# A change to a kernel

A Trainium2 kernel in raw Bass. Each change is traced through the code before it is run; then its result is given, and at the end why.

## The inputs

From the reference program:

~~~python
D_MODEL = 1024
BATCH = 1
SEQ = 512
DEPTH = 2
DEC_BATCH = 8
DEC_SEQ = 16
PAST_LEN = 256
CHUNK = 64
N_HEADS = 8
N_KV_HEADS = 2
HEAD_DIM = 64
GQA_GROUP = N_HEADS // N_KV_HEADS
ATT_WIDTH = N_HEADS * HEAD_DIM
KV_WIDTH = N_KV_HEADS * HEAD_DIM
IDX_HEADS = 8
IDX_DIM = 32
TOPK_MAX = 256
Q_BLOCK = 128
SGU_GROUPS = 4
SGU_CHUNK = 128
SGU_WIDTH = 512
SGU_GDIM = SGU_WIDTH // SGU_GROUPS
N_GROUPS = 4
EXP_PER_GROUP = 8
EXP_TOPK = 2
EXP_HIDDEN = 128
ROPE_THETA = 10000.0
EPS = 1e-6
IN_SPLITS = (ATT_WIDTH, KV_WIDTH, KV_WIDTH, IDX_HEADS * IDX_DIM, IDX_DIM, IDX_HEADS, SGU_WIDTH, SGU_WIDTH, D_MODEL, D_MODEL)
IN_OFFSETS = tuple(int(o) for o in np.cumsum(IN_SPLITS)[:-1])
IN_COLS = int(sum(IN_SPLITS))
kernel_name = 'hybrid_dsa_sgu_hmoe_stream_step'
_drawn_inputs = setup_inputs
def setup_inputs(seed: int = 0) -> dict:
    key = jax.random.key(seed)
    ks = jax.random.split(key, 23)
    def nrm(k, shape, scale):
        return scale * jax.random.normal(k, shape, jnp.float32)
    L, D = DEPTH, D_MODEL
    return {
        'x_prompt': nrm(ks[0], (BATCH, SEQ, D), 1.0),
        'x_sample': nrm(ks[1], (DEC_BATCH, DEC_SEQ, D), 1.0),
        'cache_k': nrm(ks[2], (L, DEC_BATCH, PAST_LEN, N_KV_HEADS, HEAD_DIM), 1.0),
        'cache_v': nrm(ks[3], (L, DEC_BATCH, PAST_LEN, N_KV_HEADS, HEAD_DIM), 1.0),
        'cache_kidx': nrm(ks[4], (L, DEC_BATCH, PAST_LEN, IDX_DIM), 1.0),
        'norm1': 1.0 + nrm(ks[5], (L, D), 0.02),
        'w_in': nrm(ks[6], (L, D, IN_COLS), D ** -0.5),
        'sgu_ln_g': 1.0 + nrm(ks[7], (L, SGU_WIDTH), 0.02),
        'sgu_ln_b': nrm(ks[8], (L, SGU_WIDTH), 0.02),
        'sgu_w': nrm(ks[9], (L, SGU_GROUPS, SGU_CHUNK, SGU_CHUNK), SGU_CHUNK ** -0.5),
        'sgu_b': 1.0 + nrm(ks[10], (L, SGU_GROUPS, SGU_CHUNK), 0.1),
        'w_pa': nrm(ks[11], (L, ATT_WIDTH, D), ATT_WIDTH ** -0.5),
        'w_pb': nrm(ks[12], (L, SGU_WIDTH, D), SGU_WIDTH ** -0.5),
        'w_out': nrm(ks[13], (L, D, D), D ** -0.5),
        'norm2': 1.0 + nrm(ks[14], (L, D), 0.02),
        'w_rg': nrm(ks[15], (L, D, N_GROUPS), D ** -0.5),
        'b_rg': nrm(ks[16], (L, N_GROUPS), 0.01),
        'w_re': nrm(ks[17], (L, D, N_GROUPS * EXP_PER_GROUP), D ** -0.5),
        'b_re': nrm(ks[18], (L, N_GROUPS * EXP_PER_GROUP), 0.01),
        'w_eg': nrm(ks[19], (L, N_GROUPS, EXP_PER_GROUP, D, EXP_HIDDEN), D ** -0.5),
        'w_eu': nrm(ks[20], (L, N_GROUPS, EXP_PER_GROUP, D, EXP_HIDDEN), D ** -0.5),
        'w_ed': nrm(ks[21], (L, N_GROUPS, EXP_PER_GROUP, EXP_HIDDEN, D), EXP_HIDDEN ** -0.5),
        'final_norm': 1.0 + nrm(ks[22], (D,), 0.02),
    }
def setup_inputs(seed=0):
    import zlib
    import numpy as np
    out = dict(_drawn_inputs(seed))
    spreads = {}
    factors = {'sgu_ln_b': 2.982, 'b_rg': 2.946, 'final_norm': 2.816}
    for name, (base, spread) in spreads.items():
        noise = np.random.default_rng([zlib.crc32(name.encode()), seed]).standard_normal(out[name].shape)
        drawn = base * np.exp(spread * noise) if base else spread * noise
        out[name] = jnp.asarray(drawn.astype(out[name].dtype))
    for name, factor in factors.items():
        out[name] = (out[name] * factor).astype(out[name].dtype)
    return out
~~~

## The kernel

This version passes the check below. Parts that the changes do not touch are left out, as marked.

~~~python
from contextlib import ExitStack
import numpy as np
import concourse.bass as bass
from concourse import mybir
F32, I32, U32 = mybir.dt.float32, mybir.dt.int32, mybir.dt.uint32
ALU = mybir.AluOpType
ACT = mybir.ActivationFunctionType
AX = mybir.AxisListType
P = 128
DEPTH, D = 2, 1024
SEQ, STREAMS, FRAMES, PAST = 512, 8, 16, 256
PT = SEQ // P
NT = PT + 1
ROWS = NT * P
KD = D // P
HEADS, KV, HD = 8, 2, 64
GQ = HEADS // KV
IH, ID = 8, 32
SG, SW = 4, 512
NG, NE = 4, 8
EXPERTS, HID = NG * NE, 128
# ... lines 22 to 25 left out
QKV_W = 1064
# ... lines 27 to 29 left out
BLK = 512
TOPK_P, TOPK_S = 128, 68
KEYS = [P * (t + 1) for t in range(PT)] + [PAST + FRAMES]
MB_AT = [sum(KEYS[:t]) for t in range(NT)]
MB_W = sum(KEYS)
NEG = -3.3e38
SEL = -3.4e38
# ... lines 37 to 53 stand in the diff
OUTU = (14, 15)
IDX_TILES = (3, 1, 2, 4)
# ... lines 56 to 58 left out
def landed(u):
    return 16 * sum(UNIT_DMAS[v] for v in range(u + 1) if v % SLOTS == u % SLOTS)
# ... lines 61 to 75 left out
def over(ap, n, axis, shape):
    return ap.unsqueeze(axis).broadcast_to(shape)
def build(nc, a, o):
    ctx = ExitStack()
    with ctx:
        def sb(name, shape):
            return ctx.enter_context(nc.sbuf_tensor(name, shape, F32))
        def sem(name):
            return ctx.enter_context(nc.semaphore(name))
# ... lines 85 to 87 left out
        qkv = sb("qkv", [P, NT, QKV_W])
        uv = sb("uv", [P, 2, NT, BLK])
        ring = sb("ring", [P, SLOTS, SLOT_W])
        att = sb("att", [P, GQ, ROWS])
# ... lines 92 to 94 left out
        scr = sb("scr", [P, 2048])
        ident = sb("ident", [P, P])
# ... lines 97 to 100 left out
        own = sb("own", [P, STREAMS])
        gain = sb("gain", [P, DEPTH, 2, KD])
        rbias = sb("rbias", [P, NG + EXPERTS])
# ... lines 104 to 109 stand in the diff
        lrs = stat[:, 28:33]
        half = stat[:, 33:38]
# ... lines 112 to 120 stand in the diff
            "p (s k) -> p s k", s=2)
        sgt_flat = sgt[:, :, :].rearrange("p a b -> p (a b)")
        qis = sgt_flat[:, 0:2048].rearrange("p (s h q) -> p s h q", s=2, h=IH)
# ... lines 124 to 141 left out
        def mbv(at, w):
            return mb[:, at:at + w]
# ... lines 144 to 158 left out
        ids = kt[:, 288:288 + BR + 2 * NT]
        pair_at = mbv(960, 30).rearrange("p (w k t) -> p w k t", w=3, k=2)
# ... lines 161 to 191 stand in the diff
        s_pool = sem("s_pool")
        s_rope = sem("s_rope")
        s_x = [sem(f"s_x{t}") for t in range(NT)]
        s_gain = sem("s_gain")
        s_out = sem("s_out")
        s_fin = sem("s_fin")
        s_squares = sem("s_squares")
        s_roots = sem("s_roots")
        s_fin_x = sem("s_fin_x")
# ... lines 201 to 209 stand in the diff
        names = ("early_psum early_done idx_used_pool weighted ks_rep_done score_done unit_done rows_sent sq_done x_new rs_ready xn_ready "
                 "xt_psum xt_done proj_psum proj_free rope_done rep_done kx_psum kx_done qis_done idx_psum "
                 "idx_relu idx_used qk_psum qk_done s_psum p_raw p_exp p_ready pt_psum pt_done "
                 "pv_done o_psum o_done ks_psum ks_done qts_done ln_stat ln_rs ln_done swm_ready "
# ... lines 214 to 220 stand in the diff
         pv_done, o_psum, o_done, ks_psum, ks_done, qts_done, ln_stat, ln_rs, ln_done, swm_ready,
# ... lines 222 to 239 stand in the diff
            eng.sem_clear(s_go[key])
        def idx_use(m):
# ... lines 242 to 244 left out
        def key_scores(eng, at):
            t = IDX_TILES[at]
            s = score(t)
            for h in range(IH):
                m = IH * at + h
                eng.wait_ge(idx_relu, m + 1)
# ... lines 251 to 262 left out
                eng.wait_ge(used, n)
        @block.sync
        def _(sp):
            for l in range(DEPTH):
                sp.dma_start(gain[:, l, 0, :], a["norm1"][l].rearrange("(p k) -> p k", k=KD)).then_inc(s_gain, 16)
                sp.dma_start(gain[:, l, 1, :], a["norm2"][l].rearrange("(p k) -> p k", k=KD)).then_inc(s_gain, 16)
            for t in range(PT):
                sp.dma_start(x[:, t, :], a["x_prompt"][0, t * P:(t + 1) * P, :]).then_inc(s_x[t], 16)
            sp.dma_start(x[:, PT, :], a["x_sample"].rearrange("b t d -> (b t) d")).then_inc(s_x[PT], 16)
            with sp.Fori(0, DEPTH) as L:
                w_in = a["w_in"][L].rearrange("(p k) c -> p k c", k=KD)
                def load(u, dst, src):
                    sp.dma_start(dst, src).then_inc(slot[u % SLOTS], 16)
                def at(u):
# ... lines 277 to 285 stand in the diff
                        cols(u, KI0, QKV_W - KI0)
                        for h in range(2):
# ... lines 288 to 306 left out
                    elif u in GAU:
                        if u == GAU[1]:
                            sp.wait_ge(mg_done, EARLY)
# ... lines 310 to 312 left out
                    elif u in PABU:
# ... lines 314 to 317 left out
                        for hf in range(2):
                            load(u, at(u)[:, 2048 + 1024 * hf:3072 + 1024 * hf].rearrange("p (j c) -> p j c", j=2),
                                 a["w_pb"][L].rearrange("(j p) c -> p j c", p=P)[:, 2 * hf:2 * hf + 2, c0:c0 + BLK])
                    else:
# ... lines 322 to 364 stand in the diff
                sp.sem_clear(range(layer_sems[0].num, layer_sems[-1].num + 1))
                for key in s_go:
                    sp.sem_inc(s_go[key], 1)
            for t in range(PT):
                sp.wait_ge(s_fin, t + 1)
                sp.dma_start(o[0][0, t * P:(t + 1) * P, :], x[:, t, :]).then_inc(s_out, 16)
            sp.wait_ge(s_fin, NT)
            sp.dma_start(o[1].rearrange("b t d -> (b t) d"), x[:, PT, :]).then_inc(s_out, 16)
            sp.wait_ge(s_out, 16 * NT)
        @block.gpsimd
        def _(pool):
            def power(dst, src, scale, ready, n, out_sem, w=NT):
                pool.wait_ge(ready, n)
                pool.tensor_scalar(dst, src, scale, EPS, ALU.mult, ALU.add).then_inc(s_pool, 1)
# ... lines 379 to 384 left out
            pool.sem_clear(s_pool)
            pool.affine_select(out=ident[:, :], in_=ident[:, :], compare_op=ALU.not_equal, fill=1.0,
# ... lines 387 to 399 stand in the diff
                               base=0, pattern=[[-1, P]], channel_multiplier=1)
            pool.affine_select(out=own[:, :], in_=own[:, :], compare_op=ALU.is_ge, fill=0.0,
# ... lines 402 to 412 left out
            pool.sem_inc(s_const, 1)
            pool.sem_clear(s_pool)
            with pool.Fori(0, DEPTH) as L:
# ... lines 416 to 474 left out
                pool.dma_start(ids, a["ids"]).then_inc(wr_loaded, 16)
# ... lines 476 to 480 left out
                def gather(b, q, landed_sem):
                    pool.tensor_copy(now[0][q], table[:, 0, bass.ds(b, 1)]).then_inc(s_pool, 1)
                    pool.wait_ge(s_pool, 1)
                    pool.sem_clear(s_pool)
                    pool.indirect_dma_start(out=xin[q], out_offset=None, in_=xd,
                                            in_offset=bass.IndirectOffsetOnAxis(ap=now[0][q], axis=0),
                                            bounds_check=ROWS - 1, oob_is_err=False).then_inc(landed_sem, 16)
                def scatter(b, q, z, sent_sem):
                    pool.tensor_copy(now[1][q], table[:, 1, bass.ds(b, 1)]).then_inc(s_pool, 1)
                    pool.wait_ge(s_pool, 1)
                    pool.sem_clear(s_pool)
# ... lines 492 to 522 stand in the diff
        @block.tensor
        def _(pe):
            pe.wait_ge(s_ident, 1)
            idm = ident[:, :]
# ... lines 527 to 537 left out
            with pe.Fori(0, DEPTH) as L:
# ... lines 539 to 727 left out
                for m in range(2):
                    pe.wait_ge(swm_ready, m + 1)
                    if m == 0:
                        src = unit(SU)[:, 0:512]
                    else:
                        src = unit(SU)[:, 1024:1536]
# ... lines 734 to 781 left out
                for n in range(2 * NT):
                    t, hf = divmod(n, 2)
# ... lines 784 to 816 left out
                pe.matmul(banks[5][:, 0:NT * EXPERTS], before, scr[:, P:P + NT * EXPERTS], start=True, stop=True)
# ... lines 818 to 897 stand in the diff
            def squares(t, junk, done):
                act.activation(junk, x[:, t, :], ACT.Square, accum_out=ss[:, t:t + 1]).then_inc(done, 1)
# ... lines 900 to 908 left out
            with act.Fori(0, DEPTH) as L:
# ... lines 910 to 935 left out
                for c in range(4):
                    r = slice(ID * c, ID * c + ID)
                    src = banks[0][r, 0:P].rearrange("p (s q) -> p s q", s=2)[:, :, FRAMES * c:FRAMES * c + FRAMES]
# ... lines 939 to 952 left out
                def stream_keys(g, step):
# ... lines 954 to 958 left out
                    else:
                        for c in range(2):
                            r = slice(HD * c, HD * c + HD)
                            src = banks[7][r, 0:P].rearrange("p (s q) -> p s q", s=4)[:, :, FRAMES * c:FRAMES * c + FRAMES]
# ... lines 963 to 1011 left out
                for n in range(2 * NT):
                    t, hf = divmod(n, 2)
                    act.wait_ge(mt_psum, n + 1)
                    act.activation(xt[:, 4 * hf:4 * hf + 4, t * P:(t + 1) * P],
                                   banks[n % 4][:, :].rearrange("p (k q) -> p k q", k=4), ACT.Copy).then_inc(mt_done, 1)
# ... lines 1017 to 1023 left out
                for m in range(2):
                    act.wait_ge(r_sub, m + 1)
# ... lines 1026 to 1058 stand in the diff
                next_layer(act, "act")
            for t in range(NT):
                act.activation(x[:, t, :], x[:, t, :], ACT.Copy, scale=rs[:, t:t + 1]).then_inc(s_fin_x, 1)
        @block.vector
        def _(dve):
            V = nc.vector
            count = [0]
            def then(ins):
                count[0] += 1
                ins.then_inc(dve_chain, 1)
                dve.wait_ge(dve_chain, count[0])
# ... lines 1070 to 1077 left out
            def rotate(t, c0, heads, d, table):
                h2 = d // 2
                src = qkv[:, t, c0:c0 + heads * d].rearrange("p (h a i) -> p h a i", a=2, i=h2)
# ... lines 1081 to 1091 left out
            def select(tiles):
                last = {t: count[0] for t in tiles}
# ... lines 1094 to 1098 left out
                for r in range(TOPK_P // 8):
                    turn = [(t, score(t), bests[i], TOPK_P if t < PT else TOPK_S) for i, t in enumerate(tiles)]
                    turn = [u for u in turn if 8 * r < u[3]]
# ... lines 1102 to 1124 left out
            def dispatch(L):
# ... lines 1126 to 1130 left out
                V.nop().then_inc(chosen_ready, 1)
# ... lines 1132 to 1142 left out
                for t in range(1, NT):
                    then(V.tensor_tensor(base[:, t, :], base[:, t - 1, :], total[:, t - 1, :], ALU.add))
# ... lines 1145 to 1157 stand in the diff
                    then(V.tensor_tensor(dst[:, step:], src[:, step:], src[:, :EXPERTS - step], ALU.add))
                    src, dst, step = dst, (scan_b if dst is scan_a else scan_a), 2 * step
# ... lines 1160 to 1165 left out
                then(V.tensor_tensor(start_k, start_k, whole_k, ALU.add))
                then(V.scalar_tensor_tensor(pair_at[:, 1, :, :], number_k, -1.0, start_k, ALU.add, ALU.add))
# ... lines 1168 to 1192 stand in the diff
                then(V.tensor_tensor(part, mine, gate.unsqueeze(1).broadcast_to(each), ALU.mult))
                then(V.tensor_reduce(pair_at[:, 2, :, :], part, AX.X, ALU.add))
            dve.wait_ge(s_gain, 32 * DEPTH)
            with dve.Fori(0, DEPTH) as L:
# ... lines 1197 to 1351 left out
                V.tensor_tensor(e8, l8, m8e[:, :, 0:1].broadcast_to([P, NT, NE]), ALU.subtract).then_inc(r_sub, 1)
# ... lines 1353 to 1355 left out
                then(ins)
# ... lines 1357 to 1384 stand in the diff
                        ins = V.scalar_tensor_tensor(x[:, t, :], pairs(t)[:, k, :], pair_at[:, 2, k, t:t + 1], x[:, t, :],
                                                     ALU.mult, ALU.add)
# ... lines 1387 to 1426 left out
~~~

## The check

Each version is built for the chip and then run in the instruction-level simulator with its race detector on. The run must end, and the outputs must be finite and agree with the reference within bounds. A version can fail by a data race, a semaphore race, a deadlock, NaN or inf, wrong values, a read of memory that it has not written, or a refusal by the build. The simulator fills memory that was never written with NaN and refuses most reads of bytes that still belong to an earlier tile.

## Change 1, to the kernel above

~~~diff
--- before.py
+++ after.py
@@ -37,17 +37,25 @@
 OFF = -1e30
 SLOTS = 4
 SLOT_W = KD * BLK
-BR = 96
+BR = 64
 PAIRS = 2 * ROWS
 OVER = (PAIRS - 1) // BR
-TURNS = EXPERTS // SLOTS
-AHEAD = 6
-COLS_T = EXPERTS + OVER
+ALWAYS = 2
+REST = (OVER - ALWAYS + 1) // 2
+PLAIN = EXPERTS // 2
+NB = PLAIN + ALWAYS // 2
+UNITS = EXPERTS + ALWAYS + 2 * REST
+COLS_T = UNITS // 2
+PLACES = 10
+XBUF = 4
+MAGIC = 12582912.0
+BELOW = 0.4921875
 NORM2 = ((0, NT - 2), (NT - 2, NT - 1), (NT - 1, NT))
 YBUF = 2
 AT_TABLE = 1220
 AT_OVER = AT_TABLE + 2 * COLS_T
-AT_WIDE = AT_OVER + OVER + 1 + 2 * SLOTS
+AT_WIDE = AT_OVER + ALWAYS + 2 * REST + 1 + 2 * XBUF
+assert AT_WIDE + 3 * COLS_T <= sum(KEYS)
 NOWHERE = 1e6
 (QU, KU, IU, UU, VU, KCU, VCU, SU) = range(8)
 GAU, GBU, PABU = (8, 11), (9, 12), (10, 13)
@@ -104,6 +112,8 @@
         sbias = sb("sbias", [P, 2, SG])
         corner = sb("corner", [P, SG, FRAMES])
         stat = sb("stat", [P, 92])
+        more = sb("more", [P, 4096])
+        counted = sb("counted", [P, (ALWAYS + 2 * REST) * (EXPERTS + 1)])
         ss, rs = stat[:, 0:5], stat[:, 5:10]
         mx, nmx, den, rden = (stat[:, 60 + PBUF * i:60 + PBUF * (i + 1)] for i in range(4))
         moments = stat[:, 18:28].rearrange("p (t c) -> p t c", c=2)
@@ -112,9 +122,6 @@
         bns = stat[:, 38:44]
         bests = [stat[:, c:c + 8] for c in (44, 76, 84)]
         var_e = stat[:, 52:57]
-        over_sum = stat[0:1, 57:58]
-        over_past = stat[0:1, 58:59].bitcast(I32)
-        over_new = stat[0:1, 59:60]
         qit = att[:, :, :].rearrange("p a b -> p (a b)")[:, 0:1024].rearrange("p (j r) -> p j r", j=2)
         kit = att[:, :, :].rearrange("p a b -> p (a b)")[:, 1024:1536]
         kis = att[:, :, :].rearrange("p a b -> p (a b)")[:, 1536:1536 + 2 * KEYS[PT]].rearrange(
@@ -161,31 +168,41 @@
         number_k, rank_k, whole_k, beyond_k, start_k = (
             mbv(1160 + 10 * i, 10).rearrange("p (k t) -> p k t", k=2) for i in range(5))
         start, need, scan_a, scan_b, size = (mbv(1000 + 32 * i, 32) for i in range(5))
-        table = mbv(AT_TABLE, 2 * COLS_T)[0:BR, :].bitcast(U32).rearrange("p (w b) -> p w b", w=2)
-        over_expert = mbv(AT_OVER, OVER)[0:1, :].bitcast(I32)
-        over_count = mbv(AT_OVER + OVER, 1)[0:1, :].bitcast(I32)
-        now = [[mbv(AT_OVER + OVER + 1 + SLOTS * w + q, 1)[0:BR, :].bitcast(U32) for q in range(SLOTS)] for w in range(2)]
-        wide = mbv(AT_WIDE, 2 * COLS_T)[0:BR, :].rearrange("p (w b) -> p w b", w=2)
-        pads = mbv(AT_WIDE + 2 * COLS_T, COLS_T)[0:BR, :]
+        table = mbv(AT_TABLE, 2 * COLS_T)[:, :].bitcast(U32).rearrange("p (w b) -> p w b", w=2)
+        n_over = ALWAYS + 2 * REST
+        over_expert = mbv(AT_OVER, n_over)[0:1, :].bitcast(I32)
+        over_count = mbv(AT_OVER + n_over, 1)[0:1, :].bitcast(I32)
+        now = [[mbv(AT_OVER + n_over + 1 + XBUF * w + q, 1)[:, :].bitcast(U32) for q in range(XBUF)] for w in range(2)]
+        wide = mbv(AT_WIDE, 2 * COLS_T)[:, :].rearrange("p (w b) -> p w b", w=2)
+        pads = mbv(AT_WIDE + 2 * COLS_T, COLS_T)
         ones = scr[:, 0:P]
         before = scr[:, 1728:1856]
         (chosen, total, base, rank, number) = (
             scr[:, P + 160 * i:P + 160 * (i + 1)].rearrange("p (t e) -> p t e", t=NT) for i in range(5))
         mine, part = (scr[:, P + 160 * i:P + 160 * (i + 2)].rearrange("p (k t e) -> p k t e", k=2, t=NT) for i in (5, 7))
-        onehot = att[:, :, :].rearrange("p a b -> p (a b)")[:, 0:2 * NT * (BR + COLS_T)].rearrange(
-            "p (m c) -> p m c", m=2 * NT)
-        begun = sgt_flat[0:1, 0:OVER * EXPERTS].rearrange("p (b e) -> p b e", e=EXPERTS)
-        begun_count = sgt_flat[0:1, OVER * EXPERTS:OVER * (EXPERTS + 1)]
+        att_flat = att[:, :, :].rearrange("p a b -> p (a b)")
+        onehot = att_flat[:, 0:2 * NT * (BR + UNITS)].rearrange("p (m c) -> p m c", m=2 * NT)
+        assert 2 * NT * (BR + UNITS) <= 1536
+        begun = counted[0:1, 0:n_over * EXPERTS].rearrange("p (b e) -> p b e", e=EXPERTS)
+        begun_count = counted[0:1, n_over * EXPERTS:n_over * (EXPERTS + 1)]
         xt_flat = xt[:, :, :].rearrange("p k r -> p (k r)")
-        xin_t = [xt_flat[:, KD * BR * z:KD * BR * (z + 1)].rearrange("p (k r) -> p k r", k=KD) for z in range(2)]
-        hidden = [xt_flat[:, 2 * KD * BR + BR * z:2 * KD * BR + BR * (z + 1)] for z in range(2)]
-        yout = [scr[0:BR, D * z:D * (z + 1)] for z in range(YBUF)]
-        expert_up = [ring[:, q, 0:2048] for q in range(SLOTS)] + [sgt_flat[:, 512:2560], xt_flat[:, 2048:4096]]
-        expert_down = [ring[:, q, 2048:3072] for q in range(SLOTS)] + [
-            att[:, :, :].rearrange("p a b -> p (a b)")[:, 1536:2560], xt_flat[:, 4096:5120]]
-        assert 2 * NT * (BR + COLS_T) <= 1536 and OVER * (EXPERTS + 1) <= 512 and 2 * (KD + 1) * BR <= 2048
+        xin_t = [xt_flat[:, D * z:D * (z + 1)].rearrange("p (k r) -> p k r", k=KD) for z in range(2)]
+        hidden = [xt_flat[:, 2048 + P * z:2048 + P * (z + 1)] for z in range(2)]
+        hidden_t = [xt_flat[:, 2304 + P * z:2304 + P * (z + 1)] for z in range(2)]
+        yout = [scr[:, D * z:D * (z + 1)] for z in range(YBUF)]
+        ring_flat = ring[:, :, :].rearrange("p u c -> p (u c)")
+        qkv_flat = qkv[:, :, :].rearrange("p t c -> p (t c)")
+        in_ring = [(ring_flat[:, 3072 * i:3072 * i + 2048], ring_flat[:, 3072 * i + 2048:3072 * i + 3072]) for i in range(5)]
+        places = [(more[:, 0:2048], more[:, 2048:3072]),
+                  (qkv_flat[:, 0:2048], qkv_flat[:, 4096:5120]),
+                  (qkv_flat[:, 2048:4096], more[:, 3072:4096]),
+                  in_ring[0], in_ring[1],
+                  (sgt_flat[:, 512:2560], att_flat[:, 1536:2560]),
+                  in_ring[2], in_ring[3], in_ring[4],
+                  (xt_flat[:, 2560:4608], ring_flat[:, 15360:16384])]
+        assert len(places) == PLACES
         xn2 = [uv[:, :, :, :].rearrange("p c t w -> p (c t w)")[:, D * t:D * (t + 1)] for t in range(NT)]
-        xin = [xn2[q][0:BR, :] for q in range(SLOTS)]
+        xin = [xn2[q] for q in range(XBUF)]
         banks = [ctx.enter_context(nc.psum_tensor(f"bank{i}", [P, BLK], F32)) for i in range(8)]
         s_const = sem("s_const")
         s_ident = sem("s_ident")
@@ -201,9 +218,6 @@
         s_go = {e: sem(f"s_go_{e}") for e in ("pe", "act", "dve", "pool")}
         params, ln_loaded, wr_loaded = sem("params"), sem("ln_loaded"), sem("wr_loaded")
         kv_out, sguv_out = sem("kv_out"), sem("sguv_out")
-        x_in = [sem(f"x_in{q}") for q in range(SLOTS)]
-        y_out = [sem(f"y_out{z}") for z in range(YBUF)]
-        x_over, y_over = sem("x_over"), sem("y_over")
         first = sem("arrived")
         arrived = first
         slot = [sem(f"slot{i}") for i in range(SLOTS)]
@@ -214,7 +228,7 @@
                  "sw_psum sw_done sg_psum sg_used sgt_psum sgt_done mg_gate mg_proj mg_sig mg_done "
                  "mt_psum mt_done xo_psum xo_done r_psum r_exp r_sub gu_psum silu_done h_done "
                  "xd_out chosen_ready count_psum experts_known onehot_ready table_psum table_ready "
-                 "xin_psum xin_ready turn over_free over_sent over_w y_ready y_psum dve_chain act_chain").split()
+                 "xin_psum xin_ready ht_psum ht_ready turn x_over y_over over_free over_sent over_w y_ready y_psum dve_chain act_chain").split()
         (early_psum, early_done, idx_used_pool, weighted, ks_rep_done, score_done, unit_done, rows_sent, sq_done, x_new, rs_ready, xn_ready,
          xt_psum, xt_done, proj_psum, proj_free, rope_done, rep_done, kx_psum, kx_done, qis_done, idx_psum,
          idx_relu, idx_used, qk_psum, qk_done, s_psum, p_raw, p_exp, p_ready, pt_psum, pt_done,
@@ -222,18 +236,18 @@
          sw_psum, sw_done, sg_psum, sg_used, sgt_psum, sgt_done, mg_gate, mg_proj, mg_sig, mg_done,
          mt_psum, mt_done, xo_psum, xo_done, r_psum, r_exp, r_sub, gu_psum, silu_done, h_done,
          xd_out, chosen_ready, count_psum, experts_known, onehot_ready, table_psum, table_ready,
-         xin_psum, xin_ready, turn, over_free, over_sent, over_w, y_ready, y_psum, dve_chain, act_chain) = made = [sem(n) for n in names]
+         xin_psum, xin_ready, ht_psum, ht_ready, turn, x_over, y_over, over_free, over_sent, over_w, y_ready, y_psum, dve_chain, act_chain) = made = [sem(n) for n in names]
         combine_in = [sem(f"combine_in{t}") for t in range(NT)]
-        extra = [sem(f"extra{i}") for i in range(2)]
-        layer_sems = [first, *slot, *made, *combine_in, *extra]
+        place_in = [sem(f"place_in{i}") for i in range(PLACES)]
+        x_in = [sem(f"x_in{q}") for q in range(XBUF)]
+        y_out = [sem(f"y_out{z}") for z in range(YBUF)]
+        layer_sems = [first, *slot, *made, *combine_in, *place_in, *x_in, *y_out]
         assert [s.num - first.num for s in layer_sems] == list(range(len(layer_sems)))
         xd = nc.dram_tensor("xd", (ROWS, D), F32, kind="Internal").ap()
         yd = nc.dram_tensor("yd", (2 * ROWS, D), F32, kind="Internal").ap()
         block = ctx.enter_context(nc.Block())
         def pairs(t):
             return ring[:, t % SLOTS, 2048 * (t // SLOTS):2048 * (t // SLOTS) + 2048].rearrange("p (k c) -> p k c", k=2)
-        def earlier(eng):
-            return eng.value_load(over_past[:, 0:1], min_val=0, max_val=16 * OVER * DEPTH)
         def next_layer(eng, key):
             eng.drain().then_inc(arrived, 1)
             eng.wait_ge(s_go[key], 1)
@@ -277,9 +291,24 @@
                     return ring[:, u % SLOTS, :]
                 def cols(u, c0, w=BLK):
                     load(u, at(u)[:, 0:KD * w].rearrange("p (k c) -> p k c", k=KD), w_in[:, :, c0:c0 + w])
+                def expert(i, row, landed_sem=None):
+                    up_at, down_at = places[i]
+                    for n, w in enumerate(("w_eg", "w_eu")):
+                        sp.dma_start(up_at[:, 1024 * n:1024 * n + 1024],
+                                     a[w].rearrange("l g e (p k) f -> (l g e) p (k f)", k=KD)[row]
+                                     ).then_inc(landed_sem or place_in[i], 16)
+                    sp.dma_start(down_at, a["w_ed"].rearrange("l g e f d -> (l g e) f d")[row]
+                                 ).then_inc(landed_sem or place_in[i], 16)
                 for u in range(16):
                     if u >= SLOTS:
                         sp.wait_ge(unit_done, u - SLOTS + 1)
+                    if u == PABU[0] + 1:
+                        expert(0, EXPERTS * L)
+                    if u == GAU[1] + 1:
+                        sp.wait_ge(unit_done, VCU + 1)
+                        sp.wait_ge(rows_sent, 1)
+                        expert(1, EXPERTS * L + 1)
+                        expert(2, EXPERTS * L + 2)
                     if u in (QU, KU):
                         cols(u, u * BLK)
                     elif u == IU:
@@ -322,43 +351,33 @@
                         c0 = BLK * OUTU.index(u)
                         load(u, at(u).rearrange("p (k c) -> p k c", k=KD),
                              a["w_out"][L].rearrange("(k p) c -> p k c", p=P)[:, :, c0:c0 + BLK])
-                def expert(q, row, landed_sem):
-                    for n, w in enumerate(("w_eg", "w_eu")):
-                        sp.dma_start(expert_up[q][:, 1024 * n:1024 * n + 1024],
-                                     a[w].rearrange("l g e (p k) f -> (l g e) p (k f)", k=KD)[row]
-                                     ).then_inc(landed_sem, 16)
-                    sp.dma_start(expert_down[q],
-                                 a["w_ed"].rearrange("l g e f d -> (l g e) f d")[row]).then_inc(landed_sem, 16)
-                for q in range(SLOTS):
-                    sp.wait_ge(unit_done, 13 + q)
-                    expert(q, EXPERTS * L + (q + 2), slot[q])
-                    if q == 1:
-                        expert(SLOTS, EXPERTS * L, extra[0])
+                for e, done in ((3, 13), (4, 14), (5, 14), (6, 15), (7, 15), (8, 16)):
+                    sp.wait_ge(unit_done, done)
+                    expert(e, EXPERTS * L + e)
                 for t in range(NT):
                     sp.wait_ge(xn_ready, NT + t + 1)
                     sp.dma_start(xd[t * P:(t + 1) * P, :], xn2[t]).then_inc(xd_out, 16)
                 sp.wait_ge(r_psum, 1)
-                expert(SLOTS + 1, EXPERTS * L + 1, extra[1])
-                with sp.Fori(0, TURNS - 2) as i:
-                    for q in range(SLOTS):
-                        sp.wait_ge(y_psum, SLOTS * i + (q + 3))
-                        expert(q, EXPERTS * L + (SLOTS * i + (SLOTS + q + 2)), slot[q])
-                for q in range(SLOTS - 2):
-                    sp.wait_ge(y_psum, SLOTS * (TURNS - 2) + q + 3)
-                    expert(q, EXPERTS * L + (SLOTS * (TURNS - 1) + q + 2), slot[q])
+                expert(9, EXPERTS * L + 9)
+                for e in range(PLACES, EXPERTS):
+                    sp.wait_ge(y_psum, (e - PLACES) // 2 + 1)
+                    expert(e % PLACES, EXPERTS * L + e)
                 sp.wait_ge(experts_known, 1)
+                for v in range(ALWAYS):
+                    e = EXPERTS + v
+                    row = sp.value_load(over_expert[:, v:v + 1], min_val=0, max_val=EXPERTS - 1)
+                    sp.wait_ge(y_psum, (e - PLACES) // 2 + 1)
+                    expert(e % PLACES, EXPERTS * L + row)
                 with sp.If(sp.value_load(over_count[:, 0:1], min_val=0, max_val=OVER) != 0):
-                    with sp.Fori(0, OVER) as v:
-                        sp.wait_ge(y_psum, v + EXPERTS)
-                        e = sp.value_load(over_expert[:, bass.ds(v, 1)], min_val=0, max_val=EXPERTS - 1)
-                        expert(0, EXPERTS * L + e, over_w)
-                    sp.wait_ge(y_over, earlier(sp) + (16 * OVER + 16))
+                    with sp.Fori(0, REST) as v:
+                        sp.wait_ge(y_psum, v + NB)
+                        for h in range(2):
+                            row = sp.value_load(over_expert[:, bass.ds(2 * v + (ALWAYS + h), 1)], min_val=0, max_val=EXPERTS - 1)
+                            expert(h, EXPERTS * L + row, over_w)
+                    sp.wait_ge(y_over, 16 * REST)
                     sp.sem_inc(over_sent, 1)
-                sp.wait_ge(y_psum, EXPERTS)
                 for z in range(YBUF):
-                    sp.wait_ge(y_out[z], 16 * (EXPERTS // YBUF) * L + (16 * (EXPERTS // YBUF) + 16))
-                    sp.sem_inc(turn, 1)
-                sp.wait_ge(turn, YBUF)
+                    sp.wait_ge(y_out[z], 16 * len(range(z, NB, YBUF)))
                 for t in range(NT):
                     sp.dma_start(pairs(t), yd.rearrange("(k t p) c -> t p k c", k=2, t=NT)[t]).then_inc(combine_in[t], 16)
                 sp.wait_ge(arrived, 4)
@@ -387,13 +406,10 @@
                                base=0, pattern=[[-1, P]], channel_multiplier=1).then_inc(s_ident, 1)
             power(rs, ss, 1.0 / D, s_squares, NT, s_roots)
             pool.dma_start(rope_t[:, :, :], a["rope"].rearrange("t p c -> p t c")).then_inc(s_rope, 16)
-            for q, done in enumerate((*y_out, y_over)):
-                pool.dma_start(yd[q * P:(q + 1) * P, 0:HD + ID], a["rope"][q]).then_inc(done, 16)
             pool.memset(tril[:, :], 1.0)
             pool.memset(quad[:, :, :], 0.0)
             pool.memset(pair[:, :, :], 0.0)
             pool.memset(own[:, :], 1.0)
-            pool.memset(over_sum, 0.0)
             pool.memset(mb[:, 0:P], 0.0).then_inc(s_pool, 1)
             pool.wait_ge(s_pool, 1)
             pool.affine_select(out=tril[:, :], in_=tril[:, :], compare_op=ALU.is_ge, fill=0.0,
@@ -492,31 +508,20 @@
                     pool.indirect_dma_start(out=yd, in_=yout[z], in_offset=None,
                                             out_offset=bass.IndirectOffsetOnAxis(ap=now[1][q], axis=0),
                                             bounds_check=2 * ROWS - 1, oob_is_err=False).then_inc(sent_sem, 16)
-                def next_rows(b, q):
-                    pool.wait_ge(xin_psum, b - 2)
-                    gather(b, q, x_in[q])
-                def turn_rows(i, last):
-                    for q in range(SLOTS):
-                        b = SLOTS * i + q
-                        pool.wait_ge(y_ready, b + 3)
-                        scatter(b, q, q % YBUF, y_out[q % YBUF])
-                        if not last or b + AHEAD < EXPERTS:
-                            next_rows(b + AHEAD, (q + AHEAD) % SLOTS)
-                for b in range(SLOTS):
+                for b in range(XBUF):
                     gather(b, b, x_in[b])
-                for b in range(SLOTS, AHEAD):
-                    next_rows(b, b % SLOTS)
-                whole_turns = (EXPERTS - AHEAD) // SLOTS
-                with pool.Fori(0, whole_turns) as i:
-                    turn_rows(i, False)
-                for i in range(whole_turns, TURNS):
-                    turn_rows(i, True)
+                for b in range(NB):
+                    if b + XBUF < NB:
+                        pool.wait_ge(xin_psum, b + 1)
+                        gather(b + XBUF, b % XBUF, x_in[b % XBUF])
+                    pool.wait_ge(y_ready, b + 1)
+                    scatter(b, b % XBUF, b % YBUF, y_out[b % YBUF])
                 with pool.If(pool.value_load(over_count[:, 0:1], min_val=0, max_val=OVER) != 0):
-                    with pool.Fori(0, OVER) as v:
-                        pool.wait_ge(xin_psum, v + (EXPERTS + 1))
-                        gather(v + EXPERTS, 0, x_over)
-                        pool.wait_ge(y_ready, v + (EXPERTS + 3))
-                        scatter(v + EXPERTS, 0, 0, y_over)
+                    with pool.Fori(0, REST) as v:
+                        pool.wait_ge(xin_psum, v + NB)
+                        gather(v + NB, 0, x_over)
+                        pool.wait_ge(y_ready, v + (NB + 1))
+                        scatter(v + NB, 0, 0, y_over)
                 power(rs, ss, 1.0 / D, sq_done, 2 * NT, rs_ready)
                 next_layer(pool, "pool")
             pool.dma_start(fin_gain, a["final_norm"].partition_broadcast(P)).then_inc(s_rope, 16)
@@ -818,80 +823,83 @@
                 pe.matmul(banks[6][:, 0:NT * EXPERTS], ones, scr[:, P:P + NT * EXPERTS], start=True, stop=True).then_inc(count_psum, 1)
                 for m in range(2 * NT):
                     pe.wait_ge(onehot_ready, m + 1)
-                    mm = pe.matmul(banks[5][0:BR, 0:COLS_T], onehot[:, m, 0:BR], onehot[:, m, BR:BR + COLS_T],
-                                   start=(m == 0), stop=(m == 2 * NT - 1))
+                    for h in range(2):
+                        mm = pe.matmul(banks[5][BR * h:BR * h + BR, 0:COLS_T], onehot[:, m, 0:BR],
+                                       onehot[:, m, BR + h:BR + UNITS:2],
+                                       start=(m == 0), stop=(m == 2 * NT - 1))
                 mm.then_inc(table_psum, 1)
                 pe.wait_ge(table_ready, 1)
-                pe.drain().then_inc(xin_psum, 1)
                 def rows_in(b, q):
                     for k in range(KD):
-                        mm = pe.transpose(banks[k // 4][:, (k % 4) * BR:(k % 4 + 1) * BR],
-                                          xin[q][:, k:D:KD], ident[0:BR, 0:BR])
+                        mm = pe.transpose(banks[k // 4][:, (k % 4) * P:(k % 4 + 1) * P], xin[q][:, k:D:KD], idm)
                     mm.then_inc(xin_psum, 1)
-                def up(b, q, z):
-                    for m in range(2):
-                        w = expert_up[q][:, 1024 * m:1024 * m + 1024].rearrange("p (k f) -> p k f", k=KD)
-                        for k in range(KD):
-                            mm = pe.matmul(banks[2 + z][:, BR * m:BR * m + BR], w[:, k, :], xin_t[z][:, k, :],
+                def up(two, z):
+                    for k in range(KD):
+                        for h in range(2):
+                            w = two[h][0].rearrange("p (m k f) -> p m k f", m=2, k=KD)
+                            mm = pe.matmul(banks[2 + z][BR * h:BR * h + BR, 0:2 * P].rearrange("p (m f) -> p m f", m=2),
+                                           xin_t[z][:, k, BR * h:BR * h + BR], w[:, :, k, :],
                                            start=(k == 0), stop=(k == KD - 1))
                     mm.then_inc(gu_psum, 1)
-                def down(b, q, z):
-                    pe.wait_ge(h_done, b + 3)
-                    pe.wait_ge(y_ready, b + 1)
+                def hidden_across(z):
+                    pe.transpose(banks[7][:, 0:P], hidden[z], idm).then_inc(ht_psum, 1)
+                def down(two, z):
                     for c in range(2):
-                        mm = pe.matmul(banks[4 + 2 * z + c][0:BR, :], hidden[z][:, :],
-                                       expert_down[q][:, BLK * c:BLK * c + BLK], start=True, stop=True)
+                        for h in range(2):
+                            mm = pe.matmul(banks[4 + c][BR * h:BR * h + BR, :], hidden_t[z][:, BR * h:BR * h + BR],
+                                           two[h][1][:, BLK * c:BLK * c + BLK], start=True, stop=True)
                     mm.then_inc(y_psum, 1)
-                def rows_step(i, q):
-                    pe.wait_ge(x_in[q % SLOTS], 16 * TURNS * L + (16 * i + 16 * (q // SLOTS) + 16))
-                    b = SLOTS * i + q
-                    if not (isinstance(b, int) and b == 0):
+                def two_of(b):
+                    return [places[(2 * b + h) % PLACES] for h in range(2)]
+                def rows_step(b):
+                    pe.wait_ge(x_in[b % XBUF], 16 * (b // XBUF) + 16)
+                    if b:
                         pe.wait_ge(xin_ready, 2 * b)
-                    rows_in(b, q % SLOTS)
-                def where(i, q):
-                    return SLOTS + q if isinstance(i, int) and i == 0 and q < 2 else (q - 2) % SLOTS
-                def up_step(i, q):
-                    b, place = SLOTS * i + q, where(i, q)
-                    if place < SLOTS:
-                        turn_no = (q - 2) // SLOTS
-                        pe.wait_ge(slot[place], 48 * i + (landed(12 + place) + 48 * turn_no + 48))
-                    else:
-                        pe.wait_ge(extra[place - SLOTS], 48)
+                    rows_in(b, b % XBUF)
+                def up_step(b):
+                    for h in range(2):
+                        e = 2 * b + h
+                        pe.wait_ge(place_in[e % PLACES], 48 * (e // PLACES) + 48)
                     pe.wait_ge(xin_ready, 2 * b + 2)
+                    if b >= 2:
+                        pe.wait_ge(h_done, b - 1)
+                    up(two_of(b), b % 2)
+                def across_step(b):
                     pe.wait_ge(h_done, b + 1)
-                    up(b, place, q % 2)
-                def down_step(i, q):
-                    down(SLOTS * i + q, where(i, q), q % 2)
-                rows_step(0, 0)
-                rows_step(0, 1)
-                up_step(0, 0)
-                def turn_blocks(i):
-                    for q in range(1, SLOTS + 1):
-                        rows_step(i, q + 1)
-                        up_step(i, q)
-                        down_step(i, q - 1)
-                turn_blocks(0)
-                with pe.Fori(1, TURNS - 1) as i:
-                    turn_blocks(i)
-                for q in range(1, SLOTS):
-                    if q + 1 < SLOTS:
-                        rows_step(TURNS - 1, q + 1)
-                    up_step(TURNS - 1, q)
-                    down_step(TURNS - 1, q - 1)
-                down_step(TURNS - 1, SLOTS - 1)
+                    if b:
+                        pe.wait_ge(ht_ready, b)
+                    hidden_across(b % 2)
+                def down_step(b):
+                    pe.wait_ge(ht_ready, b + 1)
+                    if b:
+                        pe.wait_ge(y_ready, b)
+                    down(two_of(b), b % 2)
+                rows_step(0)
+                rows_step(1)
+                up_step(0)
+                for b in range(NB):
+                    if b + 2 < NB:
+                        rows_step(b + 2)
+                    across_step(b)
+                    if b + 1 < NB:
+                        up_step(b + 1)
+                    down_step(b)
                 with pe.If(pe.value_load(over_count[:, 0:1], min_val=0, max_val=OVER) != 0):
-                    gathered = earlier(pe)
-                    with pe.Fori(0, OVER) as v:
-                        b = v + EXPERTS
-                        pe.wait_ge(x_over, gathered + (16 * v + 16))
+                    with pe.Fori(0, REST) as v:
+                        b = v + NB
+                        pe.wait_ge(x_over, 16 * v + 16)
                         pe.wait_ge(xin_ready, 2 * b)
                         rows_in(b, 0)
-                        pe.wait_ge(over_w, 48 * v + 48)
+                        pe.wait_ge(over_w, 96 * v + 96)
                         pe.wait_ge(xin_ready, 2 * b + 2)
-                        pe.wait_ge(h_done, b + 2)
-                        up(b, 0, 0)
-                        pe.wait_ge(y_ready, b + 2)
-                        down(b, 0, 0)
+                        pe.wait_ge(h_done, b)
+                        up(places[0:2], 0)
+                        pe.wait_ge(h_done, b + 1)
+                        pe.wait_ge(ht_ready, b)
+                        hidden_across(0)
+                        pe.wait_ge(ht_ready, b + 1)
+                        pe.wait_ge(y_ready, b)
+                        down(places[0:2], 0)
                 next_layer(pe, "pe")
         @block.scalar
         def _(act):
@@ -1026,33 +1034,33 @@
                     v = (eg, e8)[m]
                     act.activation(v, v, ACT.Exp).then_inc(r_exp, 1)
                 act.wait_ge(table_ready, 1)
-                act.drain().then_inc(y_ready, 2)
                 def silu(b, z):
                     act.wait_ge(gu_psum, b + 1)
-                    act.activation(hidden[z], banks[2 + z][:, 0:BR], ACT.Silu).then_inc(silu_done, 1)
+                    act.activation(hidden[z], banks[2 + z][:, 0:P], ACT.Silu).then_inc(silu_done, 1)
+                def across_out(b, z):
+                    act.wait_ge(ht_psum, b + 1)
+                    act.activation(hidden_t[z], banks[7][:, 0:P], ACT.Copy).then_inc(ht_ready, 1)
                 def results(b, z):
                     act.wait_ge(y_psum, b + 1)
                     for c in range(2):
-                        ins = act.activation(yout[z][:, BLK * c:BLK * c + BLK], banks[4 + 2 * z + c][0:BR, :], ACT.Copy)
+                        ins = act.activation(yout[z][:, BLK * c:BLK * c + BLK], banks[4 + c][:, :], ACT.Copy)
                     ins.then_inc(y_ready, 1)
-                def turn_out(i, last):
-                    for q in range(SLOTS):
-                        if not last or q + 1 < SLOTS:
-                            silu(SLOTS * i + (q + 1), (q + 1) % 2)
-                        act.wait_ge(y_out[q % YBUF], 16 * (EXPERTS // YBUF) * L + (32 * i + 16 * (q // YBUF) + 16))
-                        results(SLOTS * i + q, q % 2)
                 silu(0, 0)
-                with act.Fori(0, TURNS - 1) as i:
-                    turn_out(i, False)
-                turn_out(TURNS - 1, True)
+                for b in range(NB):
+                    across_out(b, b % 2)
+                    if b + 1 < NB:
+                        silu(b + 1, (b + 1) % 2)
+                    if b >= YBUF:
+                        act.wait_ge(y_out[b % YBUF], 16 * (b // YBUF))
+                    results(b, b % 2)
                 with act.If(act.value_load(over_count[:, 0:1], min_val=0, max_val=OVER) != 0):
-                    sent = earlier(act)
-                    with act.Fori(0, OVER) as v:
-                        silu(v + EXPERTS, 0)
-                        act.wait_ge(y_out[0], 16 * (EXPERTS // YBUF) * L + (16 * (EXPERTS // YBUF) + 16))
+                    with act.Fori(0, REST) as v:
+                        silu(v + NB, 0)
+                        across_out(v + NB, 0)
+                        act.wait_ge(y_out[0], 16 * len(range(0, NB, YBUF)))
                         act.sem_inc(over_free, 1)
-                        act.wait_ge(y_over, sent + (16 * v + 16))
-                        results(v + EXPERTS, 0)
+                        act.wait_ge(y_over, 16 * v)
+                        results(v + NB, 0)
                 for t in range(NT):
                     act.wait_ge(x_new, t + 1)
                     squares(t, xt_flat[:, D * t:D * (t + 1)], sq_done)
@@ -1145,13 +1153,13 @@
                 V.tensor_tensor(rank, banks[5][:, 0:NT * EXPERTS].rearrange("p (t e) -> p t e", t=NT), base, ALU.add)
                 then(V.tensor_tensor(size, base[:, NT - 1, :], total[:, NT - 1, :], ALU.add))
                 V.tensor_tensor(part, mine, rank.unsqueeze(1).broadcast_to(each), ALU.mult)
-                then(V.tensor_scalar(need, size, float(BR), None, ALU.is_gt))
-                then(V.tensor_reduce(rank_k, part, AX.X, ALU.add))
+                then(V.tensor_scalar(need, size, 1.0 / BR, -BELOW - 1.0 / BR, ALU.mult, ALU.add))
+                V.tensor_reduce(rank_k, part, AX.X, ALU.add)
+                then(V.tensor_scalar(need, need, MAGIC, -MAGIC, ALU.add, ALU.add))
                 V.tensor_scalar(beyond_k, rank_k, float(BR), None, ALU.is_ge)
-                then(V.tensor_scalar(whole_k, rank_k, float(BR), None, ALU.is_ge))
-                for j in range(2, -(-ROWS // BR)):
-                    V.scalar_tensor_tensor(need, size, float(BR * j), need, ALU.is_gt, ALU.add)
-                    then(V.scalar_tensor_tensor(whole_k, rank_k, float(BR * j), whole_k, ALU.is_ge, ALU.add))
+                V.tensor_scalar(need, need, 0.0, None, ALU.max)
+                then(V.tensor_scalar(whole_k, rank_k, 1.0 / BR, -BELOW, ALU.mult, ALU.add))
+                then(V.tensor_scalar(whole_k, whole_k, MAGIC, -MAGIC, ALU.add, ALU.add))
                 src, dst, step = need, scan_a, 1
                 while step < EXPERTS:
                     V.tensor_copy(dst[:, 0:step], src[:, 0:step])
@@ -1168,25 +1176,21 @@
                 for m in range(2 * NT):
                     k, t = divmod(m, NT)
                     V.tensor_scalar(onehot[:, m, 0:BR], ids[:, 0:BR], pair_at[:, 0, k, t:t + 1], None, ALU.is_equal)
-                    V.tensor_scalar(onehot[:, m, BR:BR + COLS_T], ids[:, 0:COLS_T], pair_at[:, 1, k, t:t + 1],
+                    V.tensor_scalar(onehot[:, m, BR:BR + UNITS], ids[:, 0:UNITS], pair_at[:, 1, k, t:t + 1],
                                     ids[:, BR + m:BR + m + 1], ALU.is_equal, ALU.mult).then_inc(onehot_ready, 1)
-                V.tensor_copy(over_count, src[0:1, EXPERTS - 1:EXPERTS])
-                V.tensor_scalar(over_new, src[0:1, EXPERTS - 1:EXPERTS], 0.0, 16.0 * OVER, ALU.is_gt, ALU.mult)
-                then(V.tensor_copy(over_past, over_sum))
-                V.tensor_tensor(over_sum, over_sum, over_new, ALU.add)
-                then(V.tensor_tensor(begun, over(start[0:1, :], OVER, 1, [1, OVER, EXPERTS]),
-                                     ids[0:1, 0:OVER].unsqueeze(2).broadcast_to([1, OVER, EXPERTS]), ALU.is_le))
+                then(V.tensor_scalar(over_count, src[0:1, EXPERTS - 1:EXPERTS], -float(ALWAYS), 0.0, ALU.add, ALU.max))
+                then(V.tensor_tensor(begun, over(start[0:1, :], n_over, 1, [1, n_over, EXPERTS]),
+                                     ids[0:1, 0:n_over].unsqueeze(2).broadcast_to([1, n_over, EXPERTS]), ALU.is_le))
                 then(V.tensor_reduce(begun_count, begun, AX.X, ALU.add))
                 then(V.tensor_scalar(over_expert, begun_count, -1.0, None, ALU.add))
                 V.nop().then_inc(experts_known, 1)
                 dve.wait_ge(table_psum, 1)
-                pair_1 = banks[5][0:BR, 0:COLS_T]
+                pair_1 = banks[5][:, 0:COLS_T]
                 then(V.tensor_scalar(pads, pair_1, 0.0, NOWHERE, ALU.is_equal, ALU.mult))
                 then(V.scalar_tensor_tensor(wide[:, 1, :], pair_1, -1.0, pads, ALU.add, ALU.add))
                 then(V.tensor_scalar(wide[:, 0, :], wide[:, 1, :], float(ROWS), -float(ROWS), ALU.is_ge, ALU.mult))
                 then(V.tensor_tensor(wide[:, 0, :], wide[:, 0, :], wide[:, 1, :], ALU.add))
                 then(V.tensor_copy(table, wide))
-                V.nop().then_inc(h_done, 2)
                 V.nop().then_inc(table_ready, 1)
                 gates()
                 each = [P, 2, NT, EXPERTS]
@@ -1357,28 +1361,25 @@
                 then(V.tensor_scalar(w16e[:, :, 0:NE], w16e[:, :, 0:NE], SEL, None, ALU.is_equal))
                 dispatch(L)
                 def rows_out(b, z):
-                    dve.wait_ge(xin_psum, b + 2)
+                    dve.wait_ge(xin_psum, b + 1)
                     for hf in range(2):
                         V.tensor_tensor(xin_t[z][:, 4 * hf:4 * hf + 4, :],
-                                        banks[hf][:, 0:4 * BR].rearrange("p (k r) -> p k r", k=4),
-                                        gain[:, bass.ds(L, 1), 1, 4 * hf:4 * hf + 4].rearrange("p l k -> p (l k)").unsqueeze(2).broadcast_to([P, 4, BR]),
+                                        banks[hf][:, :].rearrange("p (k r) -> p k r", k=4),
+                                        gain[:, bass.ds(L, 1), 1, 4 * hf:4 * hf + 4].rearrange("p l k -> p (l k)").unsqueeze(2).broadcast_to([P, 4, P]),
                                         ALU.mult).then_inc(xin_ready, 1)
                 def hidden_rows(b, z):
                     dve.wait_ge(silu_done, b + 1)
-                    V.tensor_tensor(hidden[z], hidden[z], banks[2 + z][:, BR:2 * BR], ALU.mult).then_inc(h_done, 1)
-                def turn_mid(i, last):
-                    for q in range(SLOTS):
-                        if not last or q + 1 < SLOTS:
-                            rows_out(SLOTS * i + (q + 1), (q + 1) % 2)
-                        hidden_rows(SLOTS * i + q, q % 2)
+                    V.tensor_tensor(hidden[z], hidden[z], banks[2 + z][:, P:2 * P], ALU.mult).then_inc(h_done, 1)
                 rows_out(0, 0)
-                with dve.Fori(0, TURNS - 1) as i:
-                    turn_mid(i, False)
-                turn_mid(TURNS - 1, True)
+                rows_out(1, 1)
+                for b in range(NB):
+                    hidden_rows(b, b % 2)
+                    if b + 2 < NB:
+                        rows_out(b + 2, b % 2)
                 with dve.If(dve.value_load(over_count[:, 0:1], min_val=0, max_val=OVER) != 0):
-                    with dve.Fori(0, OVER) as v:
-                        rows_out(v + EXPERTS, 0)
-                        hidden_rows(v + EXPERTS, 0)
+                    with dve.Fori(0, REST) as v:
+                        rows_out(v + NB, 0)
+                        hidden_rows(v + NB, 0)
                 for t in range(NT):
                     dve.wait_ge(combine_in[t], 16)
                     for k in range(2):
~~~

### Trace

1. Hunks in order.
- Constants: BR=64, OVER=19, ALWAYS=2, REST=9, NB=17, UNITS=52, COLS_T=26, PLACES=10, XBUF=4.
- New SBUF tensors `more` [P,4096] and `counted` [P,660]; `over_sum`, `over_past`, `over_new` removed.
- `table`, `now`, `xin`, `yout` cover 128 partitions; new `hidden_t`; ten `places` in `more`, `qkv`, `ring`, `sgt`, `att`, `xt`.
- `x_in`, `y_out`, `x_over`, `y_over` join `layer_sems`; new `place_in`, `ht_psum`, `ht_ready`.
- SP: early expert loads, unrolled refills, two fixed overflow experts, REST loop; `turn` increments removed.
- Pool: priming DMAs removed; unrolled gather/scatter.
- PE: two halves per block, transpose into bank 7, `down` always in banks 4 and 5.
- ACT: `across_out`; priming of `y_ready` removed.
- DVE: counts by MAGIC rounding; `over_count` less ALWAYS; priming of `h_done` removed.

2. Layout. MB_W = 128+256+384+512+272 = 1552. AT_OVER = 1272, AT_WIDE = 1272+20+1+8 = 1301, 1301+78 = 1379 ≤ 1552. `onehot` needs 10·116 = 1160 ≤ 1536. In `xt_flat`: `xin_t` 0..2048, `hidden` 2048..2304, `hidden_t` 2304..2560, place 9 2560..4608, all disjoint. `in_ring` ends at 15360, and place 9's down weights fill 15360..16384. `qkv_flat` holds 5320 ≥ 5120. SBUF grows by 16384+2640 = 19024 bytes per partition. The printed tensors with `x`, `xt`, `mb` and `sgt` (at least 2560 words) come to about 182 KiB; the other allocations are left out, so the total cannot be formed. Semaphores grow by a net ten.

3. Ring places against units. Unit 12 sits in slot 0 (0..4096), 13 in slot 1, 14 in slot 2, 15 in slot 3. Place 3 (0..3072) waits `unit_done` 13. Place 4 (3072..6144) waits 14. Place 6 (6144..9216) touches slot 2 and waits 15. Place 7 (9216..12288) waits 15. Place 8 (12288..15360) waits 16. Place 9 follows that wait on SP. Place 5 follows the wait for 14, as the old `expert(SLOTS, ...)` did at q == 1. Each overwrite has its wait.

4. Places 1 and 2 overwrite `qkv` after `unit_done` ≥ 7 and `rows_sent` ≥ 1, at u = 12, where `unit_done` ≥ 9 already holds. The last readers of `qkv` are left out; this stays open as a possible race. Place 0 in layer 1 follows `sp.wait_ge(arrived, 4)`.

5. Refills. Expert 10 goes to place 0 after `y_psum` ≥ 1, the end of `down(0)`, which used places 0 and 1. Expert 31 (place 1, previous owner 21, block 10) waits 11. Experts 32 and 33 (places 2, 3, block 11) wait 12. PE waits `48 * (e // PLACES) + 48`: 192 for e = 32, the fourth load of place 2. Each refill starts only after the earlier one was consumed, so no mixed counts arise. `up_step(5)` needs expert 10, which needs only `down(0)`; no cycle.

6. Main pipeline. `rows_step(2)` waits `xin_ready` ≥ 4, given by `rows_out(1, 1)`. `rows_out(b+2)` overwrites `xin_t[b%2]` after `hidden_rows(b)` waited `silu_done` ≥ b+1, which follows `up(b)`. `silu(b+1)` overwrites `hidden[(b-1)%2]` after `across_out(b)` waited `ht_psum` ≥ b+1. `across_out(b)` overwrites `hidden_t` after `results(b-2)` waited `y_psum` ≥ b−1. Bank 7 is guarded by `ht_ready` ≥ b, banks 4 and 5 by `y_ready` ≥ b. `down(0)` writes bank 5 after the wait on `table_ready`. `results(b)` waits `y_out[b%2]` ≥ 16·(b//2), the scatter of block b−2. Pool gathers b+4 after `xin_psum` ≥ b+1. These close.

7. PSUM halves. The Trainium skill, "PSUM — Partial Sum Buffer", states that a starting matmul clears bits only in the quadrants it writes, and groups in different quadrants are independent. Halves at partitions 0 and 64 share no quadrant, and all matmuls start their operands at partition 0, so they use one row tile. Legal and correct.

8. Rounding. For `whole_k`: rank 63 gives 0.4922 → 0, rank 64 gives 0.5078 → 1. For `need`: size 64 gives 1−0.5078 = 0.4922 → 0, size 65 gives 0.5078 → 1, size 0 gives −1, clamped to 0. The values are right. The `max` on `need` has no own increment, but the next `then` completes later on the in-order DVE queue before the scan reads it. `ids[:, BR + m]` moves from column 96 to 64; the host code that builds `a["ids"]` is left out, so its content cannot be checked.

9. Is the overflow branch taken? 1280 pairs over 32 experts average 40 with a spread near 6, widened by the router. More than two overflow blocks of 64 is unlikely but possible. `rows_in` for block 16 still runs, with empty rows skipped by the gather, leaving finite data from block 12 in `xin[0]`.

10. Index column `now[1][q]`. `scatter` copies into `now[1][q]` on Pool, then starts an indirect DMA reading it with `sent_sem`. The column is rewritten at b+4: is scatter b finished? Pool waited `y_ready` ≥ b+5, `results(b+4)` waited `y_out` for scatter b+2, whose `yout` writer waited scatter b. Closed. `now[0][q]` is rewritten after `xin_psum` ≥ b+1, which follows the gather's landing.

11. Semaphore counts on `y_out[z]`. These are DMA semaphores, now waited at 16·k with k from 1. Scatter b+2 adds to `y_out[z]` only after ACT passed the wait for scatter b, so ACT's waits are unambiguous. SP waits 144 and 128, the final totals; `y_over` is separate. `x_in[q]`: gather b+4 follows PE's wait for gather b. Closed.

12. Clearing at the layer end. `sp.sem_clear` now covers `x_in`, `y_out`, `x_over`, `y_over`, which Pool's indirect DMAs increment. The old code kept exactly these four outside `layer_sems`, with cumulative counts over L and priming DMAs. Are the increments ordered before the clear? SP itself waits for the full `y_out` totals. `x_in` totals (80, 64, 64, 64) were waited by PE, which then signals `arrived`. Layer 1's first gather follows `s_go["pool"]`, raised after the clear. In hardware terms the order holds. The Trainium skill, "DMA: Bandwidth & Descriptors", says a DMA semaphore is dedicated and must be 0 at first DMA use; it does not say that a clear by another engine is refused. `wr_loaded` also stays outside the range, which matches the pattern for Pool-issued DMAs, yet no printed line shows a fault.

13. `yd` before the combine. The removed priming wrote only 96 columns of three row blocks, so it never initialised `yd`; every pair row is written by a scatter, waited at the totals before `pairs(t)` loads. `pairs(t)` overwrites `ring` after scatter 16, which follows `down(16)`.

14. Weighing. No printed wait is missing and no printed value is wrong. Open points: the SBUF total after 19 KiB growth, `qkv` readers and the `ids` layout, which rest on omitted lines, and clearing Pool's DMA semaphores. The riskiest new access is `expert(1, ...)` into `qkv`, guarded by `sp.wait_ge(rows_sent, 1)`. The printed lines forecast a pass, with low confidence.

Verdict before the run: it passes the check (chance of passing: 42 in 100).

### Result

The version failed with a semaphore race.

~~~text
SemaphoreRace: Pool (I-1241) drains, which waits for semaphore $228 x_in1 to reach 128, the software DGE's count for the DMAs it queued on it, but the semaphore is at 64 after being decremented or cleared without a dma_reset: on hardware Pool is still waiting (dma_reset the semaphore before clearing it).
~~~

## Trying a fix

Pool's drain expects `x_in1` at 128, its software DGE count; the semaphore stands at 64. `x_in[1]` takes the gathers of blocks 1, 5, 9 and 13, so 64 per layer and 128 after two. The change put `x_in` and `y_out` into `layer_sems`, and `x_over` and `y_over` into `names`; `sp.sem_clear` zeroes that range after layer 0, while the DGE's count runs on. Step 12 of the trace looked at this clear but judged only its order. A repair must let these counts run over both layers. No printed line shows a `dma_reset`, so the four leave the range and waits add what earlier layers sent: a multiple of `L`, and, for the conditional overflow, `over_past`, counted only when the branch runs.

~~~diff
--- before.py
+++ after.py
@@ -123,4 +123,7 @@
         bests = [stat[:, c:c + 8] for c in (44, 76, 84)]
         var_e = stat[:, 52:57]
+        over_sum = stat[0:1, 57:58]
+        over_past = stat[0:1, 58:59].bitcast(I32)
+        over_new = stat[0:1, 59:60]
         qit = att[:, :, :].rearrange("p a b -> p (a b)")[:, 0:1024].rearrange("p (j r) -> p j r", j=2)
         kit = att[:, :, :].rearrange("p a b -> p (a b)")[:, 1024:1536]
@@ -219,4 +222,7 @@
         params, ln_loaded, wr_loaded = sem("params"), sem("ln_loaded"), sem("wr_loaded")
         kv_out, sguv_out = sem("kv_out"), sem("sguv_out")
+        x_in = [sem(f"x_in{q}") for q in range(XBUF)]
+        y_out = [sem(f"y_out{z}") for z in range(YBUF)]
+        x_over, y_over = sem("x_over"), sem("y_over")
         first = sem("arrived")
         arrived = first
@@ -229,5 +235,5 @@
                  "mt_psum mt_done xo_psum xo_done r_psum r_exp r_sub gu_psum silu_done h_done "
                  "xd_out chosen_ready count_psum experts_known onehot_ready table_psum table_ready "
-                 "xin_psum xin_ready ht_psum ht_ready turn x_over y_over over_free over_sent over_w y_ready y_psum dve_chain act_chain").split()
+                 "xin_psum xin_ready ht_psum ht_ready turn over_free over_sent over_w y_ready y_psum dve_chain act_chain").split()
         (early_psum, early_done, idx_used_pool, weighted, ks_rep_done, score_done, unit_done, rows_sent, sq_done, x_new, rs_ready, xn_ready,
          xt_psum, xt_done, proj_psum, proj_free, rope_done, rep_done, kx_psum, kx_done, qis_done, idx_psum,
@@ -237,10 +243,8 @@
          mt_psum, mt_done, xo_psum, xo_done, r_psum, r_exp, r_sub, gu_psum, silu_done, h_done,
          xd_out, chosen_ready, count_psum, experts_known, onehot_ready, table_psum, table_ready,
-         xin_psum, xin_ready, ht_psum, ht_ready, turn, x_over, y_over, over_free, over_sent, over_w, y_ready, y_psum, dve_chain, act_chain) = made = [sem(n) for n in names]
+         xin_psum, xin_ready, ht_psum, ht_ready, turn, over_free, over_sent, over_w, y_ready, y_psum, dve_chain, act_chain) = made = [sem(n) for n in names]
         combine_in = [sem(f"combine_in{t}") for t in range(NT)]
         place_in = [sem(f"place_in{i}") for i in range(PLACES)]
-        x_in = [sem(f"x_in{q}") for q in range(XBUF)]
-        y_out = [sem(f"y_out{z}") for z in range(YBUF)]
-        layer_sems = [first, *slot, *made, *combine_in, *place_in, *x_in, *y_out]
+        layer_sems = [first, *slot, *made, *combine_in, *place_in]
         assert [s.num - first.num for s in layer_sems] == list(range(len(layer_sems)))
         xd = nc.dram_tensor("xd", (ROWS, D), F32, kind="Internal").ap()
@@ -249,4 +253,6 @@
         def pairs(t):
             return ring[:, t % SLOTS, 2048 * (t // SLOTS):2048 * (t // SLOTS) + 2048].rearrange("p (k c) -> p k c", k=2)
+        def earlier(eng):
+            return eng.value_load(over_past[:, 0:1], min_val=0, max_val=16 * REST * DEPTH)
         def next_layer(eng, key):
             eng.drain().then_inc(arrived, 1)
@@ -375,8 +381,8 @@
                             row = sp.value_load(over_expert[:, bass.ds(2 * v + (ALWAYS + h), 1)], min_val=0, max_val=EXPERTS - 1)
                             expert(h, EXPERTS * L + row, over_w)
-                    sp.wait_ge(y_over, 16 * REST)
+                    sp.wait_ge(y_over, earlier(sp) + 16 * REST)
                     sp.sem_inc(over_sent, 1)
                 for z in range(YBUF):
-                    sp.wait_ge(y_out[z], 16 * len(range(z, NB, YBUF)))
+                    sp.wait_ge(y_out[z], 16 * len(range(z, NB, YBUF)) * L + 16 * len(range(z, NB, YBUF)))
                 for t in range(NT):
                     sp.dma_start(pairs(t), yd.rearrange("(k t p) c -> t p k c", k=2, t=NT)[t]).then_inc(combine_in[t], 16)
@@ -411,4 +417,5 @@
             pool.memset(pair[:, :, :], 0.0)
             pool.memset(own[:, :], 1.0)
+            pool.memset(over_sum, 0.0)
             pool.memset(mb[:, 0:P], 0.0).then_inc(s_pool, 1)
             pool.wait_ge(s_pool, 1)
@@ -853,5 +860,5 @@
                     return [places[(2 * b + h) % PLACES] for h in range(2)]
                 def rows_step(b):
-                    pe.wait_ge(x_in[b % XBUF], 16 * (b // XBUF) + 16)
+                    pe.wait_ge(x_in[b % XBUF], 16 * len(range(b % XBUF, NB, XBUF)) * L + (16 * (b // XBUF) + 16))
                     if b:
                         pe.wait_ge(xin_ready, 2 * b)
@@ -886,7 +893,8 @@
                     down_step(b)
                 with pe.If(pe.value_load(over_count[:, 0:1], min_val=0, max_val=OVER) != 0):
+                    gathered = earlier(pe)
                     with pe.Fori(0, REST) as v:
                         b = v + NB
-                        pe.wait_ge(x_over, 16 * v + 16)
+                        pe.wait_ge(x_over, gathered + (16 * v + 16))
                         pe.wait_ge(xin_ready, 2 * b)
                         rows_in(b, 0)
@@ -1052,13 +1060,14 @@
                         silu(b + 1, (b + 1) % 2)
                     if b >= YBUF:
-                        act.wait_ge(y_out[b % YBUF], 16 * (b // YBUF))
+                        act.wait_ge(y_out[b % YBUF], 16 * len(range(b % YBUF, NB, YBUF)) * L + 16 * (b // YBUF))
                     results(b, b % 2)
                 with act.If(act.value_load(over_count[:, 0:1], min_val=0, max_val=OVER) != 0):
+                    sent = earlier(act)
                     with act.Fori(0, REST) as v:
                         silu(v + NB, 0)
                         across_out(v + NB, 0)
-                        act.wait_ge(y_out[0], 16 * len(range(0, NB, YBUF)))
+                        act.wait_ge(y_out[0], 16 * len(range(0, NB, YBUF)) * L + 16 * len(range(0, NB, YBUF)))
                         act.sem_inc(over_free, 1)
-                        act.wait_ge(y_over, 16 * v)
+                        act.wait_ge(y_over, sent + 16 * v)
                         results(v + NB, 0)
                 for t in range(NT):
@@ -1180,4 +1189,7 @@
                                     ids[:, BR + m:BR + m + 1], ALU.is_equal, ALU.mult).then_inc(onehot_ready, 1)
                 then(V.tensor_scalar(over_count, src[0:1, EXPERTS - 1:EXPERTS], -float(ALWAYS), 0.0, ALU.add, ALU.max))
+                V.tensor_scalar(over_new, src[0:1, EXPERTS - 1:EXPERTS], float(ALWAYS), 16.0 * REST, ALU.is_gt, ALU.mult)
+                then(V.tensor_copy(over_past, over_sum))
+                V.tensor_tensor(over_sum, over_sum, over_new, ALU.add)
                 then(V.tensor_tensor(begun, over(start[0:1, :], n_over, 1, [1, n_over, EXPERTS]),
                                      ids[0:1, 0:n_over].unsqueeze(2).broadcast_to([1, n_over, EXPERTS]), ALU.is_le))
~~~

No semaphore that Pool's DMAs raise in the printed lines stays in the cleared range, so `x_in1` should stand at 128 when Pool drains. Per layer `x_in` gains 80, 64, 64 and 64, and `y_out` gains 144 and 128; the waits use those counts. `stat` columns 57 to 59 served this purpose before, and the semaphore total is unchanged. Risks are a fault in the register waits or in the final values, which the stop hid. A pass is likely. Chance of passing: 80 in 100.

The patched version passed the check.

The pass confirms the cause: with the four outside the range, the drain is met. No message shows whether the overflow branch ran, so `earlier` is not proven, and the patched version was not run on a chip. It cures the fault, giving up the change's per-layer counts. "A repair must let these counts run over both layers" is too strong: the message names another repair, a `dma_reset` of the semaphore before it is cleared, which was not tried. "judged only its order" is too narrow: step 12 also asked whether the clear "is refused".

## Why change 1 failed

The deciding rule comes from the message: a Pool drain waits until each semaphore that its DMAs raise reaches the software DGE's running count, and a clear without `dma_reset` leaves that count standing; on hardware Pool would still be waiting. The clear also stands in the passing kernel, where these semaphores were declared before `first`, outside the range, so semaphore and count stayed equal.

The trace in hindsight. Step 12 reached the place and let it go: "In hardware terms the order holds." It asked whether the increments precede the clear and whether a clear by another engine is refused, but never paired the clear with Pool's `eng.drain()`. The passing code kept these semaphores outside the range at the price of per-layer offsets and `earlier`, while SP-fed `slot` and `combine_in` were cleared. That split should have ranked first in step 14.

The totals (80, 64, 64, 64) are right. Two details of step 12 are off: `params` and `kv_out` were outside too, besides the `wr_loaded` that the step itself names, so "exactly these four" is too narrow, and the priming DMAs fed only `y_out` and `y_over`. Step 2's "about 182 KiB" is too low once `more` and `counted` are included: the tensors it names then come to about 199 KiB. The patched version passes without touching the `qkv` loads of step 4 or the `ids` column of step 8.

To carry over. When a change moves semaphores into a range that is cleared between loop trips, find the queue whose DMAs increment each one. A semaphore fed by Pool-issued DMAs that is cleared or decremented without `dma_reset`, so that it stands below the software DGE's count that a later Pool drain waits for, is refused as a semaphore race even when every explicit wait count is right.
